# A change to a kernel

A Trainium2 kernel in Tile. Each change is traced through the code before it is run; then its result is given, and at the end why.

## The inputs

From the reference program:

~~~python
D_MODEL = 1024
BATCH = 1
SEQ = 1024
DEPTH = 2
CTX_LEN = 256
GRID_W = 64
D_MIX = D_MODEL
EPS = 1e-6
A_HEADS = 4
A_DK = 128
A_DV = 128
A_QK_WIDTH = A_HEADS * A_DK
A_WIDTH = A_HEADS * A_DV
A_CONV = 5
A_CHUNK = 64
B_HEADS = 4
B_NOPE = 64
B_ROPE = 32
B_V = 64
B_Q_LORA = 192
B_KV_LORA = 128
B_WIDTH = B_HEADS * B_V
B_QBLOCK = 128
ROPE_THETA = 10000.0
C_WIDTH = D_MIX - A_WIDTH - B_WIDTH
C_CONV = 3
IN_SIZES = (A_QK_WIDTH, A_QK_WIDTH, A_WIDTH, A_WIDTH, 2 * A_HEADS, 2 * A_HEADS,
            B_Q_LORA, B_KV_LORA + B_ROPE, B_WIDTH,
            C_WIDTH, C_WIDTH, C_WIDTH, C_WIDTH)
N_IN = sum(IN_SIZES)
kernel_name = "hybrid_parallel_heads_dit_block"
F32 = jnp.float32
_drawn_inputs = setup_inputs
def setup_inputs(seed: int = 0) -> dict:
    key = jax.random.key(seed)
    ks = jax.random.split(key, 20)
    nrm = lambda k, shape, s: jax.random.normal(k, shape, F32) * s
    x = nrm(ks[0], (BATCH, SEQ, D_MODEL), 1.0)
    c = nrm(ks[1], (BATCH, D_MODEL), 1.0)
    ctx = nrm(ks[2], (BATCH, CTX_LEN, D_MODEL), 1.0)
    c_ctx = nrm(ks[3], (D_MODEL,), 1.0)
    w_ada = nrm(ks[4], (DEPTH, D_MODEL, 3 * D_MODEL), 0.5 * D_MODEL ** -0.5)
    b_ada = nrm(ks[5], (DEPTH, 3 * D_MODEL), 0.02)
    norm_g = 1.0 + nrm(ks[6], (DEPTH, D_MODEL), 0.1)
    w_in = nrm(ks[7], (DEPTH, D_MODEL, N_IN), D_MODEL ** -0.5)
    gdn_conv = nrm(ks[8], (DEPTH, A_CONV, 2 * A_QK_WIDTH + A_WIDTH), A_CONV ** -0.5)
    gdn_a_log = jnp.log(jax.random.uniform(ks[9], (DEPTH, 2, A_HEADS), F32, 1.0, 16.0))
    dt = jnp.exp(jax.random.uniform(ks[10], (DEPTH, 2, A_HEADS), F32, math.log(1e-3), math.log(1e-1)))
    gdn_dt_bias = dt + jnp.log(-jnp.expm1(-dt))
    gdn_norm_g = 1.0 + nrm(ks[11], (DEPTH, A_DV), 0.1)
    mla_q_norm_g = 1.0 + nrm(ks[12], (DEPTH, B_Q_LORA), 0.1)
    mla_w_qb = nrm(ks[13], (DEPTH, B_Q_LORA, B_HEADS * (B_NOPE + B_ROPE)), B_Q_LORA ** -0.5)
    mla_kv_norm_g = 1.0 + nrm(ks[14], (DEPTH, B_KV_LORA), 0.1)
    mla_w_kvb = nrm(ks[15], (DEPTH, B_KV_LORA, B_HEADS * (B_NOPE + B_V)), B_KV_LORA ** -0.5)
    conv_w = nrm(ks[16], (DEPTH, C_CONV, C_WIDTH), C_CONV ** -0.5)
    w_out = nrm(ks[17], (DEPTH, D_MIX, D_MODEL), D_MIX ** -0.5)
    final_norm_g = 1.0 + nrm(ks[18], (D_MODEL,), 0.1)
    return {"x": x, "c": c, "ctx": ctx, "c_ctx": c_ctx, "w_ada": w_ada, "b_ada": b_ada,
            "norm_g": norm_g, "w_in": w_in, "gdn_conv": gdn_conv, "gdn_a_log": gdn_a_log,
            "gdn_dt_bias": gdn_dt_bias, "gdn_norm_g": gdn_norm_g, "mla_q_norm_g": mla_q_norm_g,
            "mla_w_qb": mla_w_qb, "mla_kv_norm_g": mla_kv_norm_g, "mla_w_kvb": mla_w_kvb,
            "conv_w": conv_w, "w_out": w_out, "final_norm_g": final_norm_g}
def setup_inputs(seed=0):
    import zlib
    import numpy as np
    out = dict(_drawn_inputs(seed))
    spreads = {}
    factors = {'ctx': 4.294,
     'c_ctx': 5.896,
     'gdn_norm_g': 2.864,
     'mla_q_norm_g': 8.0,
     'mla_w_qb': 4.418,
     'mla_kv_norm_g': 8.0}
    for name, (base, spread) in spreads.items():
        noise = np.random.default_rng([zlib.crc32(name.encode()), seed]).standard_normal(out[name].shape)
        drawn = base * np.exp(spread * noise) if base else spread * noise
        out[name] = __import__('jax').numpy.asarray(drawn.astype(out[name].dtype))
    for name, factor in factors.items():
        out[name] = (out[name] * factor).astype(out[name].dtype)
    return out
~~~

## The kernel

This version passes the check below. Parts that the changes do not touch are left out, as marked.

~~~python
from contextlib import ExitStack
import concourse.bass as bass
import concourse.tile as tile
from concourse import mybir
from concourse._compat import with_exitstack
F32 = mybir.dt.float32
F32R = mybir.dt.float32r
ACTF = mybir.ActivationFunctionType
ALU = mybir.AluOpType
AX = mybir.AxisListType
D = 1024
KD = 8
NT = 10
NX = 8
TOK = 1280
EPS = 1e-6
O_Q, O_K, O_V, O_ZA, O_AB, O_ZB, O_H, O_BG, O_CG, O_ZC = 0, 512, 1024, 1536, 2048, 2416, 2672, 2928, 3184, 3440
N_AB = 368
C_ID, C_SUM, C_UP, C_LO, C_ONE, C_COS, C_SIN, C_END = 0, 128, 160, 288, 416, 544, 672, 800
GROUPS = ((0, 512), (512, 512), (1024, 256))
SEGS = ((0, 2, 1024), (1024, 1030, 256))
PADW = 1288
# ... lines 23 to 43 left out
):
    nc = tc.nc
    DEPTH = w_ada.shape[0]
    sb = ctx.enter_context(tc.tile_pool(name="sb", bufs=1))
    ps = ctx.enter_context(tc.tile_pool(name="ps", bufs=1, space=bass.MemoryType.PSUM))
    dr = ctx.enter_context(tc.tile_pool(name="dr", bufs=1, space=bass.MemoryType.DRAM))
    BUFS = {"B16": 7, "B4": 2, "W8": 2, "T5": 5, "P4": 4, "P2": 7, "sm": 4, "h5": 2, "br": 1, "st": 8}
    def st(shape, tag, dtype=F32, name=None):
        return sb.tile(shape, dtype, tag=tag, name=name or tag, bufs=BUFS[tag])
    def const(shape, name, dtype=F32):
        return sb.tile(shape, dtype, tag=name, name=name, bufs=1)
    def bank():
        return ps.tile([128, 512], F32, tag="b", name="bank", bufs=8)
    def dram(shape, name):
        return dr.tile(shape, F32, tag=name, name=name, bufs=1)
    V, A, P, T, S = nc.vector, nc.scalar, nc.gpsimd, nc.tensor, nc.sync
    def bc(ap, n):
        return ap.unsqueeze(2).to_broadcast([ap.shape[0], ap.shape[1], n])
    def split(raw, hi, lo, eng=V):
        A.activation(out=hi, in_=raw, func=ACTF.Copy)
        eng.tensor_tensor(out=lo, in0=raw, in1=hi.bitcast(F32), op=ALU.subtract)
    def copy_a(out, in_):
        A.activation(out=out, in_=in_, func=ACTF.Copy)
    def mm3(outp, pairs):
        n = len(pairs)
        for q, (lh, rh) in enumerate(pairs):
            ins = T.matmul(outp, lhsT=lh, rhs=rh, start=q == 0, stop=q == n - 1)
        return ins
    def queue_behind(ins, before):
        tc.add_manual_dep(ins.ins, before.ins.name, mybir.DependencyInfo(mybir.DependencyClass.NoSync, mybir.DependencyReason.DATA), reason="order")
    class Sched:
        def __init__(self):
            self.now = 0.0
            self.lanes = []
        def add(self, *gens):
            for g in gens:
                self.lanes.append([self.now, g])
        def pool(self, gens, width):
            it = iter(gens)
            def worker():
                for g in it:
                    yield from g
            self.add(*[worker() for _ in range(width)])
        def tick(self, dt):
            self.now += dt
            for lane in list(self.lanes):
                if lane[0] <= self.now:
                    d = next(lane[1], self)
                    if d is self:
                        self.lanes.remove(lane)
                    else:
                        lane[0] = self.now + (3.0 if d is None else d)
        def until(self, cond):
            n = 0
            while not cond():
                self.tick(1.0)
                n += 1
                assert n < 3000
    sch = Sched()
    class Flags(dict):
        def put(self, key, delay=0.0):
            self[key] = sch.now + delay
        def ok(self, *keys):
            return all(k in self and self[k] <= sch.now for k in keys)
    ccol = st([128, 2, KD], "sm", name="ccol")
    S.dma_start(out=ccol, in_=cvec)
# ... lines 110 to 144 left out
    LY = [dict(A2=const([128, 2, KD], f"A2{l}"), B2=const([128, 2, KD], f"B2{l}"), col=const([128, 102], f"col{l}"),
               gate=dram([2, D], f"gate_d{l}")) for l in range(DEPTH)]
    def vectors(l):
        S.dma_start(out=LY[l]["col"], in_=vecs[l])
    csum = cst[:, C_SUM:C_SUM + 32]
    class Ada:
        def __init__(self, l, thirds):
            self.l, self.thirds, self.y = l, thirds, LY[l]
            self.pc = None
        def load(self, third, q, k4, wa):
            c0 = third * 1024 + 256 * q
            S.dma_start(out=wa, in_=w_ada[self.l, 512 * k4:512 * k4 + 512, c0:c0 + wa.shape[2]].rearrange("(k p) f -> p k f", p=128))
        def mm(self, k4, wa, pm):
            for r in range(4):
                T.matmul(pm[32 * r:32 * r + 32, 0:256], lhsT=csl[:, 4 * k4 + r, :], rhs=wa[:, r, :],
                         start=k4 == 0, stop=k4 == 1, tile_position=(0, 32 * r))
        def bias(self, q):
            c0 = 2048 + 256 * q
            brow = st([2, 256], "br", name="brow")
            S.dma_start(out=brow, in_=b_ada[self.l, c0:c0 + 256].partition_broadcast(2))
            return brow
# ... lines 166 to 180 left out
            def row(c0):
                return cols[:, c0 + 2 * q:c0 + 2 * q + 2].unsqueeze(1).to_broadcast([128, 2, 2])
# ... lines 183 to 185 left out
        def lane(self):
            todo = [(t, q, k4) for t in self.thirds for q in range(4) for k4 in range(2)]
            def get(n):
                wa = st([128, 4, 256], "P4", name="wa")
                self.load(*todo[n], wa)
                return wa
            for n, (t, q, k4) in enumerate(todo):
                if k4 == 0:
                    brow = self.bias(q) if t == 2 else None
# ... lines 195 to 201 left out
    def x_src(l, i):
        if l:
            return xs_d[i]
        return x[0, i * 128:(i + 1) * 128, :] if i < NX else ctx_in[0, (i - NX) * 128:(i - NX + 1) * 128, :]
    def alloc_h(g):
        n = GROUPS[g][1]
        if g < 2:
            return tuple(st([128, KD, n], "B16", F32R, name=f"h_{w}") for w in ("hi", "lo"))
        hc = st([128, 2, KD, n], "B16", F32R, name="h_c")
        return hc[:, 0], hc[:, 1]
    def grp(i):
        return 0 if i < 4 else (1 if i < 8 else 2)
    def load_x(l, i):
        xt = st([128, D], "T5", name="xt")
        S.dma_start(out=xt, in_=x_src(l, i))
        return xt
    def x_norm(xt, dst=None, tag="P4"):
        s2 = st([128, 1], "st", name="s2")
        jk = st([128, D], tag, name="jk")
        A.activation(out=jk, in_=xt, func=ACTF.Square, accum_out=s2)
        P.tensor_scalar(s2, s2, 1.0 / D, EPS, ALU.mult, ALU.add)
        P.tensor_tensor(s2, s2, nhalf[:, 0:1], ALU.pow)
        dst = jk if dst is None else dst
        V.tensor_scalar(dst, xt, s2, None, ALU.mult)
        return dst
    def h_tile(l, i, xn, h):
        y = LY[l]
        t = 1 if i >= NX else 0
        off = i * 128 - GROUPS[grp(i)][0]
        for q in range(2):
            pt = bank()
            for k in range(4):
                T.transpose(pt[:, k * 128:(k + 1) * 128], xn[:, (4 * q + k) * 128:(4 * q + k + 1) * 128], ident)
            hm = st([128, 4, 128], "P2", name="hm")
            for k in range(4):
                kk = 4 * q + k
                A.activation(out=hm[:, k], in_=pt[:, k * 128:(k + 1) * 128], func=ACTF.Identity,
                             scale=y["A2"][:, t, kk:kk + 1], bias=y["B2"][:, t, kk:kk + 1])
            hi, lo = (w[:, 4 * q:4 * q + 4, off:off + 128] for w in h)
            V.tensor_copy(out=hi, in_=hm)
            V.tensor_tensor(out=lo, in0=hm, in1=hi.bitcast(F32), op=ALU.subtract)
            yield 1.0
    A.activation(out=csl[:, :, 0:2].rearrange("p k t -> p t k"), in_=ccol, func=ACTF.Silu)
    ad = Ada(0, (0, 1))
    aws = [st([128, 4, 1024], "B16", name="wa0") for _ in range(4)]
    def aw(n):
        t, hf, k4 = n // 4, (n // 2) % 2, n % 2
        ad.load(t, 2 * hf, k4, aws[2 * t + k4][:, :, 512 * hf:512 * hf + 512])
# ... lines 250 to 258 left out
    def load_w(l, c0):
        wr = st([128, KD, 128], "P4", name="wr")
        S.dma_start(out=wr, in_=w_blk[l, (c0 - (O_ZB - O_AB if c0 >= O_ZB else 0)) // 128])
        return wr
    def split_w(wr):
        w = st([128, 2, KD, 128], "W8", F32R, name="w")
        split(wr, w[:, 0], w[:, 1])
        return w
    for l in range(DEPTH):
        last = l == DEPTH - 1
        n_act = NX if last else NT
        col = LY[l]["col"]
        wm, wmf = [], Flags()
        def load_mla(ahead=2):
            wm.extend(st([128, KD, N_AB], "B16", F32R, name=f"wm_{w}") for w in ("hi", "lo"))
            def get(k2):
                wr = st([128, 2, N_AB], "P4", name="wr")
                S.dma_start(out=wr, in_=w_ab[l, :, 2 * k2:2 * k2 + 2])
                return wr
            raws = [get(k2) for k2 in range(ahead)]
            for k2 in range(4):
                yield 2.0
                kk = slice(2 * k2, 2 * k2 + 2)
                split(raws.pop(0), wm[0][:, kk], wm[1][:, kk])
                if k2 + ahead < 4:
                    raws.append(get(k2 + ahead))
            wmf.put(0)
        def rope(dst, i, nh):
            x0, x1 = dst[..., 0::2], dst[..., 1::2]
            t = st([128, 4, 4, 16], "sm", name="rt")
            cb = cos[:, i:i + 1, :].to_broadcast([128, nh, 16])
            sb_ = sin[:, i:i + 1, :].to_broadcast([128, nh, 16])
            P.tensor_tensor(t[:, 0, 0:nh], x0, cb, ALU.mult)
            P.tensor_tensor(t[:, 1, 0:nh], x1, sb_, ALU.mult)
            P.tensor_tensor(t[:, 2, 0:nh], x0, sb_, ALU.mult)
            P.tensor_tensor(t[:, 3, 0:nh], x1, cb, ALU.mult)
            P.tensor_tensor(x0, t[:, 0, 0:nh], t[:, 1, 0:nh], ALU.subtract)
            P.tensor_tensor(x1, t[:, 2, 0:nh], t[:, 3, 0:nh], ALU.add)
        def mla_tile(i):
            off = i * 128 - GROUPS[grp(i)][0]
            h_hi, h_lo = hg[grp(i)]
            pm = bank()
            mm3(pm[:, 0:N_AB], [(lh[:, k, off:off + 128], rh[:, k, :]) for lh, rh in ((h_hi, wm[0]), (h_lo, wm[0]), (h_hi, wm[1]))
                                for k in range(KD)])
            V.tensor_copy(out=ab[:, i, :], in_=pm[:, 0:16])
# ... lines 304 to 306 left out
            s1 = st([128, 2], "st", name="s1")
            for q, (a0, a1) in enumerate(((0, 192), (192, 320))):
                A.activation(out=jk[:, 0:a1 - a0], in_=ml[:, a0:a1], func=ACTF.Square, scale=float(a1 - a0) ** -0.5, accum_out=s1[:, q:q + 1])
            P.tensor_scalar(s1, s1, 1.0, EPS, ALU.mult, ALU.add)
            P.tensor_tensor(s1, s1, nhalf[:, 0:2], ALU.pow)
            for q, (a0, a1) in enumerate(((0, 192), (192, 320))):
                V.tensor_scalar(ml[:, a0:a1], ml[:, a0:a1], s1[:, q:q + 1], None, ALU.mult)
            if i < NX:
                rope(ml[:, 320:352].unsqueeze(1), i, 1)
            S.dma_start(out=mla_d[i], in_=ml)
        def to_rows(src, slot):
            pr = bank()
            T.transpose(pr[0:80, 0:128], src, ident)
            rr = st([80, 128], "sm", name="rr")
            copy_a(rr, pr[0:80, 0:128])
            S.dma_start(out=row_d[slot], in_=rr)
# ... lines 323 to 364 left out
        def segs(n_tok):
            return [s for s in SEGS if s[0] < n_tok]
        def parts(n_tok):
            return [(g, t0, n, 2 + t0 if g < 2 else 1030) for g, (t0, n) in enumerate(GROUPS) if t0 < n_tok]
        class Block:
            def __init__(self, c0, n_tok, post0, post1=None):
                self.c0, self.n_tok, self.post0, self.post1 = c0, n_tok, post0, post1
                self.ps = {}
            def load(self):
                self.wr = load_w(l, self.c0)
            def split(self):
                self.w = split_w(self.wr)
            def mm(self, g):
                t0, n = GROUPS[g]
                pb = bank()
                for q, (wi, hi) in enumerate(((0, 0), (0, 1), (1, 0))):
                    for k in range(KD):
                        T.matmul(pb[:, 0:n], lhsT=self.w[:, wi, k, :], rhs=hg[g][hi][:, k, :], start=q + k == 0, stop=q == 2 and k == KD - 1)
                    sch.tick(0.0034 * n)
                self.ps[g] = pb
        def borders(pad):
            for a0, a1 in ((0, 2), (1026, 1030), (1286, 1288)):
                P.memset(pad[:, a0:a1], 0.0)
        def conv(pad, taps, hi):
            acc = st([128, PADW], "T5", name="acc")
            r = len(taps) // 2
            A.activation(out=acc[:, 2:hi], in_=pad[:, 2:hi], func=ACTF.Copy, scale=col[:, taps[r]:taps[r] + 1])
            for t, ci in enumerate(taps):
                if t != r:
                    V.scalar_tensor_tensor(out=acc[:, 2:hi], in0=pad[:, 2 + t - r:hi + t - r], scalar=col[:, ci:ci + 1],
                                           in1=acc[:, 2:hi], op0=ALU.mult, op1=ALU.add)
            return acc
        KQ = {}
        def kq(nm, h, i):
            if i < NX:
                return KQ[nm][0][:, h, i * 128:(i + 1) * 128]
            return KQ[nm][1][:, h, (i - NX) * 128:(i - NX + 1) * 128]
        def conv_block(nm, h):
            n_tok = 1024 if (last and nm == "q") else TOK
            hi = 1026 if n_tok == 1024 else 1286
            base = {"q": 0, "k": 4, "v": 8}[nm] + h
# ... lines 406 to 422 left out
            def src(i):
                if nm != "v":
                    return kq(nm, h, i)
                o = 2 + i * 128 if i < NX else 1030 + (i - NX) * 128
                return hold["acc"][:, o:o + 128]
# ... lines 428 to 460 left out
                    def bco_rows():
                        bt = st([128, 2, NT, 4], "h5", name="bt")
                        P.tensor_copy(out=bt, in_=bco.rearrange("p i (d h) -> p d i h", d=2))
                        yield 12.0
                        to_rows(bt.rearrange("p d i h -> p (d i h)"), 2)
                        prepped.put("rows", 4.0)
# ... lines 467 to 476 left out
            def post_g(b, g):
                t0, n = GROUPS[g]
                if "z" not in hold:
                    hold["z"] = st([128, TOK], "T5", name="zs")
                A.activation(out=hold["z"][:, t0:t0 + n], in_=b.ps[g][:, 0:n], func=ACTF.Silu)
                if t0 + n == n_tok_a:
                    S.dma_start(out=dst[j, :, 0:n_tok_a], in_=hold["z"][:, 0:n_tok_a])
            def post0(b):
                for g, _, _, _ in parts(n_tok_a):
                    post_g(b, g)
# ... lines 487 to 518 left out
        def prep(i):
# ... lines 520 to 524 left out
            E = st([128, 4, 128], "P2", name="E")
# ... lines 526 to 531 left out
            M = st([128, 4, 128], "P2", name="M")
# ... lines 533 to 542 left out
        def prep_q(i):
            E = st([128, 4, 128], "P2", name="Eq")
# ... lines 545 to 559 left out
        def base_inverse(bt, tiles):
# ... lines 561 to 571 left out
            L = st([128, 32, 32], "T5", name="L")
# ... lines 573 to 575 left out
            N = Mb
# ... lines 577 to 591 left out
        def merge(i, bt, tl):
            while not based.ok(bt):
                yield 1.0
            M = st([128, 4, 128], "P2", name="Mm")
# ... lines 596 to 599 left out
            Z = tt[:, 1024:1152].rearrange("p (h c) -> p h c", h=4)
            N = st([128, 2, 4, 128], "P4", name="N")
# ... lines 602 to 643 left out
            for h in range(4):
                for d in range(2):
                    a, e = 64 * d, 64 * (1 - d)
                    T.matmul(z23[e:e + 64, h, :], lhsT=M[a:a + 64, h, e:e + 64], rhs=nt6[a:a + 64, h, :],
                             start=True, stop=True, tile_position=(a, e))
            A.activation(out=Z2, in_=z23, func=ACTF.Copy, scale=-1.0)
            yield
            n23 = bank()[:, 0:256].rearrange("p (h c) -> p h c", h=4)
            for h in range(4):
                for d in range(2):
                    a, e = 64 * d, 64 * (1 - d)
                    T.matmul(n23[a:a + 64, h, :], lhsT=Z2[e:e + 64, h, :], rhs=N[e:e + 64, d, h, e:e + 64],
                             start=True, stop=True, tile_position=(e, a))
            for d in range(2):
                a, e = 64 * d, 64 * (1 - d)
# ... lines 659 to 663 left out
        def run_blocks(blocks, hooks):
            n = len(blocks)
            for q in range(n):
                if q in hooks:
                    hooks[q]()
                b = blocks[q]
                for n_g, (g, _, w, _) in enumerate(parts(b.n_tok)):
                    b.mm(g)
                    if n_g == 0 and q > 1 and blocks[q - 2].post1:
                        blocks[q - 2].post1(blocks[q - 2])
                if q + 2 < n:
# ... lines 675 to 707 left out
        def kv_lane(i):
            while len(merged) < NT:
                yield 1.0
            if "c" not in qkv:
                qkv["c"] = [st([128, TOK], "T5", F32R, name=f"ckv{w}") for w in range(2)]
                qkv["pe"] = st([128, TOK], "T5", name="pes")
# ... lines 714 to 726 left out
        act = [i for i in (8, 9, 0, 1, 2, 3, 4, 5, 6, 7) if i < n_act]
        qgs = [g for g in (2, 0, 1) if g < 2 or not last]
        QA, Q = {}, {}
        def q_rows(g):
# ... lines 731 to 752 left out
        def q_head(g, h):
# ... lines 754 to 756 left out
            pq = bank()[:, 0:n]
            mm3(pq, [(wq[:, 0, h], qa[:, 0, 0:n]), (wq[:, 0, h], qa[:, 1, 0:n]), (wq[:, 1, h], qa[:, 0, 0:n]),
                     (wq[:, 2, h], qb[:, 0:n]), (wq[:, 3, h], qb[:, 0:n])])
            qt = st([128, 2, 512], "P4", F32R, name="qt")
            hi, lo = qt[:, 0, 0:n], qt[:, 1, 0:n]
            w = 96 if rot is None else 64
            copy_a(hi[0:w], pq[0:w])
            V.tensor_tensor(out=lo[0:w], in0=pq[0:w], in1=hi[0:w].bitcast(F32), op=ALU.subtract)
            if rot is not None:
                r1 = st([128, 512], "P2", name="r1")
                r2 = st([128, 512], "P2", name="r2")
# ... lines 768 to 770 left out
                copy_a(hi[64:96], r1[64:96])
                P.tensor_tensor(lo[64:96], r1[64:96], hi[64:96].bitcast(F32), ALU.subtract)
            Q[g, h] = dict(qt=qt)
        z2 = [z_block(O_ZA, j, za_d) for j in range(2)]
        bl = [conv_block(nm, h) for nm in ("k", "q") for h in range(4)]
        bl += [c_block(j, q) for j in range(2) for q in range(4)]
        bl += [conv_block("v", h) for h in range(4)]
        bl += [z_block(O_ZA, j, za_d) for j in range(2, 4)] + [z_block(O_ZB, j, zb_d) for j in range(2)]
        todo = [8, 9] * last + [i for i in range(NT) if i < NX or not last]
        def mla_next():
            i = todo.pop(0)
            mla_tile(i)
            sch.tick(3.7)
        def fill(cond):
            while not cond():
                if todo and wmf.ok(0) and hdone.ok(todo[0]):
                    mla_next()
                else:
                    sch.tick(1.0)
                    assert sch.now < 1e4, (l, todo, hdone, wmf)
        free = Flags()
        def adas():
            yield from Ada(l, (2,)).lane()
            if not last:
                yield from Ada(l + 1, (0, 1)).lane()
            free.put("ada")
        if l == 0:
            def x_lane(i):
                xt = load_x(0, i)
                yield 5.0
                x_norm(xt, xt)
                yield 2.0
                if grp(i) not in hg:
                    hg[grp(i)] = alloc_h(grp(i))
                yield from h_tile(0, i, xt, hg[grp(i)])
                hdone.put(i, 1.0)
            ml = load_mla(4)
            x4.append(load_x(0, 1))
            next(ml)
            x4 += [load_x(0, i) for i in range(2, 4)]
            S.dma_start(out=cst[:, C_UP:C_END], in_=cst_in[:, C_UP:C_END])
            ends = []
            for t in (0, 1):
                for hf in range(2):
                    pms = [bank(), bank()]
                    for k4 in range(2):
# ... lines 817 to 819 left out
                        if k4 == 0:
                            for e in ends:
                                next(e, None)
                    ends = [ad.close(t, 2 * hf + j, pms[j]) for j in range(2)]
                    for e in ends:
                        next(e)
                    if t == 1 and hf == 0:
                        x_norm(x4[0], x4[0], "T5")
            for e in ends:
                next(e, None)
            next(ml)
            next(ml)
            hg[0] = alloc_h(0)
            for i in range(4):
                for j in ((1, 2), (3,), (), ())[i]:
                    x_norm(x4[j], x4[j], "T5")
                for _ in h_tile(0, i, x4[i], hg[0]):
                    next(ml, None)
                hdone.put(i)
                if i == 1:
# ... lines 840 to 859 left out
        bl[1].load()
        if not last:
            for b in z2:
                b.mm(1)
                b.post_g(b, 1)
            fill(lambda: hdone.ok(8, 9))
        for q, b in enumerate(z2):
            g = parts(n_tok_a)[-1][0]
            b.mm(g)
            bl[q].split()
            b.post_g(b, g)
        bl[2].load()
        if not last:
            vectors(l + 1)
        fill(lambda: not todo)
        def start_prep_q():
            def lane():
                for i in range(n_act):
                    yield from prep_q(i)
                free.put("q")
            sch.add(lane())
        def start_prep():
            sch.pool([prep(i) for bt in batches for i in bt], 1)
        def start_base():
            def bases():
                for bt in range(3):
                    yield from base_inverse(bt, batches[bt])
            sch.add(bases())
        def start_merge():
            todo_m = list(merges)
            def worker(first):
                while todo_m:
                    if first or (len(based) == 3 and free.ok("ada", "q")):
                        yield from todo_m.pop(0)
                    else:
                        yield 1.0
            sch.add(worker(True), worker(False))
        def start_kv():
            sch.pool([kv_lane(i) for i in range(NT)], 3)
        sch.add(gates_())
        if last:
            sch.add(adas())
        run_blocks(bl, {4: start_prep, 5: start_base, 9: start_prep_q, 8: start_merge, 21: start_kv})
# ... lines 903 to 907 left out
        vt = st([128, 8, 512], "B16", name="vt")
        vx = vt[:, 0:5].rearrange("p a (b f) -> p (a b) f", b=2)
        def v_tile(i):
            cs = slice(i * 128, (i + 1) * 128)
            pv = bank()
            wv = wk[:, :, 256:512]
            mm3(pv[:, 0:256], ((ckv[0][:, cs], wv[:, 0]), (ckv[1][:, cs], wv[:, 0]), (ckv[0][:, cs], wv[:, 1])))
            copy_a(vx[:, i], pv[:, 0:256])
        def k_pair(h0):
            ws = wk[:, :, 64 * h0:64 * h0 + 128]
            for g in (2, 0, 1):
                t0, n = GROUPS[g]
                cs = slice(t0, t0 + n)
                pk = bank()
                mm3(pk[:, 0:n], ((ws[:, 0], ckv[0][:, cs]), (ws[:, 0], ckv[1][:, cs]), (ws[:, 1], ckv[0][:, cs])))
                for r in range(2):
                    h = h0 + r
                    hi, lo = (kh[:, h, cs], kl[:, h, cs]) if g < 2 else (kc[:, 0, h, :], kc[:, 1, h, :])
                    pr = pk[64 * r:64 * r + 64, 0:n]
                    copy_a(hi[0:64], pr)
                    V.tensor_tensor(out=lo[0:64], in0=pr, in1=hi[0:64].bitcast(F32), op=ALU.subtract)
                    copy_a(hi[64:97], pes[64:97, cs])
                    (V if h < 2 else P).tensor_tensor(out=lo[64:96], in0=pes[64:96, cs], in1=hi[64:96].bitcast(F32), op=ALU.subtract)
        def a_keys(g):
            return [8, 9] if g == 2 else list(range(NT))
        def key_tile(h, kt):
            if kt < NX:
                return kh[:, h, kt * 128:(kt + 1) * 128], kl[:, h, kt * 128:(kt + 1) * 128]
            return kc[:, 0, h, (kt - NX) * 128:(kt - NX + 1) * 128], kc[:, 1, h, (kt - NX) * 128:(kt - NX + 1) * 128]
        def a_max(u):
            g = u["g"]
            m = GROUPS[g][1] // 128
            nm = u["nm"] = st([128, 8], "st", name="nm")
            for j in range(m):
                for r in range(2):
                    h = 2 * u["pair"] + r
                    mx = st([128, 4], "st", name="mx")
                    for gk, (t0, n) in enumerate(GROUPS):
                        if g == 2 and gk < 2:
                            continue
                        pb = bank()
                        T.matmul(pb[:, 0:n], lhsT=Q[g, h]["qt"][0:96, 0, j * 128:(j + 1) * 128],
                                 rhs=kh[0:96, h, t0:t0 + n] if gk < 2 else kc[0:96, 0, h, :], start=True, stop=True)
                        V.tensor_reduce(mx[:, gk:gk + 1], pb[:, 0:n], AX.X, ALU.max)
                        if gk < 2:
                            yield
                    V.tensor_reduce(nm[:, r * m + j:r * m + j + 1], mx[:, 2 if g == 2 else 0:3], AX.X, ALU.max, negate=True)
                    yield
        def a_shift(u):
            m = GROUPS[u["g"]][1] // 128
            pn = bank()
            T.transpose(pn[0:2 * m, 0:128], u["nm"][:, 0:2 * m], ident)
            rw = st([8, 128], "h5", F32R, name="rw")
            copy_a(rw[0:2 * m], pn[0:2 * m, 0:128])
            for r, gh in enumerate(heads(u)):
                S.dma_start(out=Q[gh]["qt"][96:97, 0, 0:128 * m].bitcast(F32).rearrange("p (j t) -> p j t", j=m), in_=rw[r * m:(r + 1) * m].bitcast(F32))
        def a_scores(u, kts, filler):
            g, pair = u["g"], u["pair"]
            n = GROUPS[g][1]
            pts = [st([128, 2, 512], "T5", name="probT") for _ in range(2)]
            for kk, kt in enumerate(kts):
                for r in range(2):
                    h = 2 * pair + r
                    qt = Q[g, h]["qt"]
                    hi, lo = key_tile(h, kt)
                    pb = bank()[:, 0:n]
                    u["last"] = mm3(pb, [(hi[0:97], qt[0:97, 0, 0:n]), (hi[0:96], qt[0:96, 1, 0:n]), (lo[0:96], qt[0:96, 0, 0:n])])
                    A.activation(out=pts[r][:, kk, 0:n], in_=pb, func=ACTF.Exp)
                    sch.tick(0.0014 * n)
                    filler()
            return pts
        def a_pv(u, kts, pts, after=None):
            g, pair = u["g"], u["pair"]
            n = GROUPS[g][1]
            keys = a_keys(g)
            if "po" not in u:
                u["po"] = bank()
            with tc.high_priority(offset=400):
                for kk, kt in enumerate(kts):
                    for r in range(2):
                        hh = 2 * pair + r
                        ins = T.matmul(u["po"][64 * r:64 * r + 64, 0:n], lhsT=vx[:, kt, hh * 64:hh * 64 + 64], rhs=pts[r][:, kk, 0:n],
                                 start=kt == keys[0], stop=kt == keys[-1], tile_position=(0, 64 * r))
                        if after is not None:
                            queue_behind(ins, after)
            for r in range(2):
                acc = vt[:, 5 + r, 0:n]
                ab_ = [pts[r][:, kk, 0:n] for kk in range(2)]
                if kts[0] == keys[0]:
                    ins = [(ab_[0], ab_[1])]
                else:
                    ins = [(acc, ab_[0]), (acc, ab_[1])]
                for a0, a1 in ins:
                    if r:
                        P.tensor_tensor(acc, a0, a1, ALU.add)
                    else:
                        V.tensor_tensor(out=acc, in0=a0, in1=a1, op=ALU.add)
        def a_out(u):
            g, pair = u["g"], u["pair"]
            t0, n = GROUPS[g]
            zb = st([128, 512], "P2", name="zb")[:, 0:n]
            S.dma_start(out=zb, in_=zb_d[pair, :, t0:t0 + n])
            yield 1.5
            sm = bank()[:, 0:n]
            for r in range(2):
                T.matmul(sm[64 * r:64 * r + 64], lhsT=cst[:, C_ONE:C_ONE + 64], rhs=vt[:, 5 + r, 0:n], start=True, stop=True,
                         tile_position=(0, 64 * r))
            rc = vt[:, 7, 0:n]
            V.reciprocal(out=rc, in_=sm)
            V.tensor_tensor(out=rc, in0=u["po"][:, 0:n], in1=rc, op=ALU.mult)
            P.tensor_tensor(zb, zb, rc, ALU.mult)
            S.dma_start(out=bx_d[pair, :, t0:t0 + n], in_=zb)
        order = ([8, 9] + list(range(8)), [9, 8] + list(range(7, -1, -1)))
        ring = [st([128, 8, 4, 128], "B16", name=f"ring{q}") for q in range(2)]
        rpos = {"n": 0}
        def rslot():
            rpos["n"] = (rpos["n"] + 1) % 14
            return ring[rpos["n"] // 8][:, rpos["n"] % 8]
        seen = {}
        recurred = Flags()
        def recur(d):
            Sd = ring[1][:, 6 + d]
            def load(i):
                ld = {}
                for nm, src in (("vr", vr_d[i]), ("n", nn_d[i, :, d]), ("kt", kt_d[i])):
                    ld[nm] = rslot()
                    S.dma_start(out=ld[nm], in_=src)
                if i < n_act:
                    ld["qk"] = rslot()
                    S.dma_start(out=ld["qk"], in_=qk_d[i, :, d])
                    if i != order[d][0]:
                        ld["qd"] = rslot()
                        S.dma_start(out=ld["qd"], in_=row_d[1, i * 8 + g0:i * 8 + g0 + 4, :].partition_broadcast(128))
                return ld
            g0 = 4 * d
            nxt = None
            for s, i in enumerate(order[d]):
                if nxt is None:
                    while not merged.ok(i):
                        yield 1.0
                    nxt = load(i)
                    yield 3.0
                ld = nxt
                nxt = None
                need_o = i < n_act
                qd = ld.get("qd")
                X = ld["vr"]
                if s:
                    p3 = bank().rearrange("p (h f) -> p h f", h=4)
                    for h in range(4):
                        T.matmul(p3[:, h], lhsT=kq("k", h, i), rhs=Sd[:, h], start=True, stop=True)
                    for h in range(4):
                        V.scalar_tensor_tensor(out=X[:, h], in0=p3[:, h], scalar=negeg[:, i, g0 + h:g0 + h + 1], in1=X[:, h],
                                               op0=ALU.mult, op1=ALU.add)
                    if need_o:
                        qsrc = KQ["q"][0][:, :, i * 128:(i + 1) * 128] if i < NX else KQ["q"][1][:, :, (i - NX) * 128:(i - NX + 1) * 128]
                        P.tensor_tensor(qd, qd, qsrc, ALU.mult)
                    yield 2.8
                v3 = bank().rearrange("p (h f) -> p h f", h=4)
                for h in range(4):
                    T.matmul(v3[:, h], lhsT=ld["n"][:, h], rhs=X[:, h], start=True, stop=True)
                vd = st([128, 4, 128], "P2", name="vd")
                V.tensor_tensor(out=vd, in0=v3, in1=bc(bd[:, i, g0:g0 + 4], 128), op=ALU.mult)
                if need_o:
                    vv = ld["vr"]
                    for h in range(4):
                        A.activation(out=vv[:, h], in_=v3[:, h], func=ACTF.Copy, scale=bco[:, i, g0 + h:g0 + h + 1])
                yield 2.6
                d3 = bank().rearrange("p (h f) -> p h f", h=4)
                for h in range(4):
                    T.matmul(d3[:, h], lhsT=ld["kt"][:, h], rhs=vd[:, h], start=True, stop=True)
                if need_o:
                    o3 = bank().rearrange("p (h f) -> p h f", h=4)
                    for h in range(4):
                        if s:
                            T.matmul(o3[:, h], lhsT=qd[:, h], rhs=Sd[:, h], start=True, stop=False)
                        T.matmul(o3[:, h], lhsT=ld["qk"][:, h], rhs=vv[:, h], start=not s, stop=True)
                if s:
                    for h in range(4):
                        V.scalar_tensor_tensor(out=Sd[:, h], in0=Sd[:, h], scalar=gtot[:, i, g0 + h:g0 + h + 1], in1=d3[:, h],
                                               op0=ALU.mult, op1=ALU.add)
                else:
                    V.tensor_copy(out=Sd, in_=d3)
                if need_o:
                    ot = st([128, 4, 128], "P2", name="ot")
                    if i in seen:
                        S.dma_start(out=ot, in_=o_d[i])
                        V.tensor_tensor(out=ot, in0=o3, in1=ot, op=ALU.add)
                    else:
                        copy_a(ot, o3)
                    S.dma_start(out=o_d[i], in_=ot)
                    seen[i] = True
                if s + 1 < NT and merged.ok(order[d][s + 1]):
                    nxt = load(order[d][s + 1])
                yield 2.0
            recurred.put(d)
        sch.add(recur(0), recur(1))
        units = [dict(g=g, pair=p) for g in qgs for p in range(2)]
        def heads(u):
            return [(u["g"], 2 * u["pair"] + r) for r in range(2)]
        def warm(u, vs):
            for g, h in heads(u):
                q_head(g, h)
            sch.tick(2.4)
            mg = a_max(u)
            for i in vs:
                for _ in range(2):
                    next(mg, None)
                v_tile(i)
                sch.tick(0.8)
            for _ in mg:
                sch.tick(0.25)
            a_shift(u)
        k_pair(0)
        sch.tick(1.7)
        sch.until(lambda: qgs[0] in QA)
        warm(units[0], range(8 if last else NT))
        k_pair(2)
        sch.tick(1.7)
        if last:
            for i in (8, 9):
                v_tile(i)
            sch.tick(0.8)
        else:
            warm(units[1], ())
# ... lines 1133 to 1137 left out
        def load_wo():
            while not recurred.ok(0, 1):
                yield 1.0
            for nm, src in (("gate_x", LY[l]["gate"][0]), ("gate_c", final_norm_g if last else LY[l]["gate"][1])):
                gates.append(st([128, D], "B4", name=nm))
                S.dma_start(out=gates[-1], in_=src.partition_broadcast(128))
            for q in range(2):
                wh = st([128, KD, 512], "B16", F32R, name="wo_hi")
                wl = st([128, KD, 512], "B16", F32R, name="wo_lo")
                yield from load_wo_half(q, wh, wl)
                wo.append((wh, wl))
            wof.put(0, 3.0)
        def load_wo_half(q, wh, wl):
            for k in range(KD):
                wr = st([128, 512], "P2", name="wr")
                S.dma_start(out=wr, in_=w_out[l, 128 * k:128 * k + 128, 512 * q:512 * q + 512])
                yield 1.5
                split(wr, wh[:, k], wl[:, k], P)
                yield 1.5
        def finish(i):
# ... lines 1158 to 1186 left out
            for q in range(2):
                pw = bank()
                wh, wl = wo[q]
                mm3(pw, [(mix[:, a_, k], w_[:, k]) for a_, w_ in ((0, wh), (1, wh), (0, wl)) for k in range(KD)])
                cs = slice(512 * q, 512 * q + 512)
                tm = st([128, 512], "P2", name="tm")
                V.tensor_tensor(out=tm, in0=pw, in1=gates[0 if i < NX else 1][:, cs], op=ALU.mult)
                V.tensor_tensor(out=xt[:, cs], in0=xt[:, cs], in1=tm, op=ALU.add)
                if last:
                    if q == 0:
                        sf = st([128, 2], "st", name="sf")
                    A.activation(out=tm, in_=xt[:, cs], func=ACTF.Square, scale=D ** -0.5, accum_out=sf[:, q:q + 1])
            if not last:
                S.dma_start(out=xs_d[i], in_=xt)
                return
            V.scalar_tensor_tensor(out=sf[:, 0:1], in0=sf[:, 0:1], scalar=EPS, in1=sf[:, 1:2], op0=ALU.add, op1=ALU.add)
            P.tensor_tensor(sf[:, 0:1], sf[:, 0:1], nhalf[:, 0:1], ALU.pow)
            for q in range(2):
                cs = slice(512 * q, 512 * q + 512)
                V.scalar_tensor_tensor(out=xt[:, cs], in0=xt[:, cs], scalar=sf[:, 0:1], in1=gates[1][:, cs], op0=ALU.mult, op1=ALU.mult)
                S.dma_start(out=out[0, i * 128:(i + 1) * 128, cs], in_=xt[:, cs])
        done, hdone, zpre = {}, Flags(), []
        fg = [finish(i) for i in act]
        hg.clear()
        def ahead(q):
            for lag in (2, 1, 0):
                if 0 <= q - lag < n_act:
                    next(fg[q - lag], None)
        def h_lane(i, nl):
            xn = x_norm(done[i], done[i] if i in act[6:9] else None)
            yield 2.0
            while grp(i) == 1 and not wof.ok(1):
                yield 1.0
            if grp(i) not in hg:
                hg[grp(i)] = alloc_h(grp(i))
            yield from h_tile(nl, i, xn, hg[grp(i)])
            hdone.put(i, 1.0)
        sch.add(load_wo())
        prev = None
        for x_, u in enumerate(units):
            keys = a_keys(u["g"])
            steps = [keys[q:q + 2] for q in range(0, len(keys), 2)]
            nxt = units[x_ + 1] if (1 if last else 2) <= x_ + 1 < nu else None
            if nxt:
                mg = a_max(nxt)
            def filler():
                if nxt and (len(steps) == 1 or 1 <= q <= 3):
                    for _ in range(6 if len(steps) == 1 else 2):
                        if next(mg, u) is not u:
                            sch.tick(0.25)
            for q, kts in enumerate(steps):
                if nxt and q == 0:
                    sch.until(lambda: nxt["g"] in QA)
                    for gh in heads(nxt):
                        q_head(*gh)
                    sch.tick(2.4)
                    if nxt["pair"] == 1 and nxt["g"] == 0:
                        sch.add(q_rows(1))
                if nxt and q == 4:
                    a_shift(nxt)
                pts = a_scores(u, kts, filler)
                if prev:
                    a_pv(*prev, after=u["last"])
                    if prev[0] is not u:
                        sch.add(a_out(prev[0]))
                        for gh in heads(prev[0]):
                            Q.pop(gh)
                    sch.tick(0.0035 * GROUPS[prev[0]["g"]][1])
                prev = (u, kts, pts)
                if nxt and len(steps) == 1:
                    for _ in mg:
                        pass
                    a_shift(nxt)
                if x_ == nu - 1 and q in (1, 3):
                    sch.until(lambda: len(recurred) == 2)
                    ahead(q // 2)
        a_pv(*prev)
        sch.add(a_out(prev[0]))
        Q.clear()
        ahead(2)
        sch.tick(1.8)
        sch.until(lambda: wof.ok(0))
        for q in range(3, n_act + 3):
            ahead(q)
            next(fg[q - 3], None)
            if q < n_act + 2:
                sch.tick(10.4)
            if last:
                continue
            if q > n_act:
                zpre.append(split_w(zr))
            if n_act <= q < n_act + 2:
                zr = load_w(l + 1, O_ZA + 128 * (q - n_act))
            if q == n_act + 2:
                wof.put(1)
            sch.add(h_lane(act[q - 3], l + 1))
_OUTS = [((1, 1024, 1024), 'float32')]
def _constants():
    import numpy as np
    a = np.zeros((128, C_END), np.float32)
    a[:, C_ID:C_ID + 128] = np.eye(128)
    a[:, C_UP:C_UP + 128] = np.triu(np.ones((128, 128)))
    a[:, C_LO:C_LO + 128] = np.tril(np.ones((128, 128)))
    a[:, C_ONE:C_ONE + 128] = 1.0
    r = np.repeat(np.arange(16), 64).astype(np.float32)
    w = np.tile(np.arange(64), 16).astype(np.float32)
# ... lines 1293 to 1301 left out
def _layout(inputs):
# ... lines 1303 to 1311 left out
    rows[:, 76] = np.tile(inputs["mla_q_norm_g"][:, 128:192], (1, 2))
# ... lines 1313 to 1330 left out
def kernel(**inputs):
    import numpy as _np
    import concourse.bacc as _bacc
    import concourse.tile as _tile
    from concourse import mybir as _mybir
    from concourse.bass_utils import run_bass_kernel_spmd as _run
    nc = _bacc.Bacc("TRN2", target_bir_lowering=False, num_devices=1)
    arrays, args = {}, []
    for name, a in _layout(inputs).items():
        arrays[f"in_{name}_dram"] = a
        args.append(nc.dram_tensor(f"in_{name}_dram", a.shape, _mybir.dt.from_np(a.dtype), kind="ExternalInput").ap())
    for i, (shape, dtype) in enumerate(_OUTS):
        dt = _mybir.dt.from_np(_np.dtype(dtype))
        args.append(nc.dram_tensor(f"out_{i}_dram", shape, dt, kind="ExternalOutput").ap())
    with _tile.TileContext(nc, schedule_with_timeline_sim=True) as tc:
        kernel_body(tc, *args)
    r = _run(nc, [arrays], core_ids=[0])
# ... lines 1348 to 1350 left out
~~~

## The check

Each version is built for the chip and then run in the instruction-level simulator with its race detector on. The run must end, and the outputs must be finite and agree with the reference within bounds. A version can fail by a data race, a semaphore race, a deadlock, NaN or inf, wrong values, a read of memory that it has not written, or a refusal by the build. The simulator fills memory that was never written with NaN and refuses most reads of bytes that still belong to an earlier tile. Tile gives a tile its slot at its first write; tiles of one tag take their slots in the order in which the code first writes them, while other ready work may be reordered; a deadlock over slots is found when the kernel is built.

## Change 1, to the kernel above

~~~diff
--- before.py
+++ after.py
@@ -67,10 +67,7 @@
     def mm3(outp, pairs):
         n = len(pairs)
         for q, (lh, rh) in enumerate(pairs):
-            ins = T.matmul(outp, lhsT=lh, rhs=rh, start=q == 0, stop=q == n - 1)
-        return ins
-    def queue_behind(ins, before):
-        tc.add_manual_dep(ins.ins, before.ins.name, mybir.DependencyInfo(mybir.DependencyClass.NoSync, mybir.DependencyReason.DATA), reason="order")
+            T.matmul(outp, lhsT=lh, rhs=rh, start=q == 0, stop=q == n - 1)
     class Sched:
         def __init__(self):
             self.now = 0.0
@@ -971,25 +968,22 @@
                     qt = Q[g, h]["qt"]
                     hi, lo = key_tile(h, kt)
                     pb = bank()[:, 0:n]
-                    u["last"] = mm3(pb, [(hi[0:97], qt[0:97, 0, 0:n]), (hi[0:96], qt[0:96, 1, 0:n]), (lo[0:96], qt[0:96, 0, 0:n])])
+                    mm3(pb, [(hi[0:97], qt[0:97, 0, 0:n]), (hi[0:96], qt[0:96, 1, 0:n]), (lo[0:96], qt[0:96, 0, 0:n])])
                     A.activation(out=pts[r][:, kk, 0:n], in_=pb, func=ACTF.Exp)
                     sch.tick(0.0014 * n)
                     filler()
             return pts
-        def a_pv(u, kts, pts, after=None):
+        def a_pv(u, kts, pts):
             g, pair = u["g"], u["pair"]
             n = GROUPS[g][1]
             keys = a_keys(g)
             if "po" not in u:
                 u["po"] = bank()
-            with tc.high_priority(offset=400):
-                for kk, kt in enumerate(kts):
-                    for r in range(2):
-                        hh = 2 * pair + r
-                        ins = T.matmul(u["po"][64 * r:64 * r + 64, 0:n], lhsT=vx[:, kt, hh * 64:hh * 64 + 64], rhs=pts[r][:, kk, 0:n],
-                                 start=kt == keys[0], stop=kt == keys[-1], tile_position=(0, 64 * r))
-                        if after is not None:
-                            queue_behind(ins, after)
+            for kk, kt in enumerate(kts):
+                for r in range(2):
+                    hh = 2 * pair + r
+                    T.matmul(u["po"][64 * r:64 * r + 64, 0:n], lhsT=vx[:, kt, hh * 64:hh * 64 + 64], rhs=pts[r][:, kk, 0:n],
+                             start=kt == keys[0], stop=kt == keys[-1], tile_position=(0, 64 * r))
             for r in range(2):
                 acc = vt[:, 5 + r, 0:n]
                 ab_ = [pts[r][:, kk, 0:n] for kk in range(2)]
@@ -998,16 +992,13 @@
                 else:
                     ins = [(acc, ab_[0]), (acc, ab_[1])]
                 for a0, a1 in ins:
-                    if r:
-                        P.tensor_tensor(acc, a0, a1, ALU.add)
-                    else:
-                        V.tensor_tensor(out=acc, in0=a0, in1=a1, op=ALU.add)
+                    P.tensor_tensor(acc, a0, a1, ALU.add)
         def a_out(u):
             g, pair = u["g"], u["pair"]
             t0, n = GROUPS[g]
             zb = st([128, 512], "P2", name="zb")[:, 0:n]
             S.dma_start(out=zb, in_=zb_d[pair, :, t0:t0 + n])
-            yield 1.5
+            yield 4.0
             sm = bank()[:, 0:n]
             for r in range(2):
                 T.matmul(sm[64 * r:64 * r + 64], lhsT=cst[:, C_ONE:C_ONE + 64], rhs=vt[:, 5 + r, 0:n], start=True, stop=True,
@@ -1062,7 +1053,7 @@
                     if need_o:
                         qsrc = KQ["q"][0][:, :, i * 128:(i + 1) * 128] if i < NX else KQ["q"][1][:, :, (i - NX) * 128:(i - NX + 1) * 128]
                         P.tensor_tensor(qd, qd, qsrc, ALU.mult)
-                    yield 2.8
+                    yield 3.4
                 v3 = bank().rearrange("p (h f) -> p h f", h=4)
                 for h in range(4):
                     T.matmul(v3[:, h], lhsT=ld["n"][:, h], rhs=X[:, h], start=True, stop=True)
@@ -1072,7 +1063,7 @@
                     vv = ld["vr"]
                     for h in range(4):
                         A.activation(out=vv[:, h], in_=v3[:, h], func=ACTF.Copy, scale=bco[:, i, g0 + h:g0 + h + 1])
-                yield 2.6
+                yield 3.0
                 d3 = bank().rearrange("p (h f) -> p h f", h=4)
                 for h in range(4):
                     T.matmul(d3[:, h], lhsT=ld["kt"][:, h], rhs=vd[:, h], start=True, stop=True)
@@ -1102,6 +1093,8 @@
                 yield 2.0
             recurred.put(d)
         sch.add(recur(0), recur(1))
+        in_order = tc.manual_schedule(engines={mybir.EngineType.PE})
+        in_order.__enter__()
         units = [dict(g=g, pair=p) for g in qgs for p in range(2)]
         def heads(u):
             return [(u["g"], 2 * u["pair"] + r) for r in range(2)]
@@ -1246,7 +1239,7 @@
                     a_shift(nxt)
                 pts = a_scores(u, kts, filler)
                 if prev:
-                    a_pv(*prev, after=u["last"])
+                    a_pv(*prev)
                     if prev[0] is not u:
                         sch.add(a_out(prev[0]))
                         for gh in heads(prev[0]):
@@ -1264,6 +1257,7 @@
         sch.add(a_out(prev[0]))
         Q.clear()
         ahead(2)
+        in_order.__exit__(None, None, None)
         sch.tick(1.8)
         sch.until(lambda: wof.ok(0))
         for q in range(3, n_act + 3):
~~~

### Trace

1. Hunks in the diff's order.
 - `mm3` no longer returns the last matmul, and `queue_behind` goes.
 - `a_scores` no longer stores `u["last"]`.
 - `a_pv` loses `after`, `tc.high_priority` and the NoSync edges. Its matmuls into bank `u["po"]` keep operands and flags.
 - The running sums `acc = vt[:, 5 + r, 0:n]` go to Pool for both r, where r = 0 was on Vector.
 - `a_out` waits `yield 4.0` in place of 1.5, between the load of `zb` and the matmuls that read `vt[:, 5 + r]`.
 - `recur` yields 3.4 in place of 2.8 and 3.0 in place of 2.6.
 - `tc.manual_schedule(engines={PE})` is entered after the `recur` lanes are added and left after `ahead(2)`.
 - The call becomes `a_pv(*prev)`.

2. Are removed names still used? The printed readers of `u["last"]`, `queue_behind` and the result of `mm3` were the call `a_pv(*prev, after=u["last"])`, `a_pv` and `a_scores`, and all changed together. Other printed `mm3` calls drop the result. The removed edges were NoSync, so they carried queue order only. The data order of `pts` and `po` comes from Tile's access tracking, and the Trainium skill (PSUM) states that matmul writes land in issue order.

3. Can the in-order Tensor queue starve on slots? Score matmuls of a step write four banks, read by Scalar into `pts`; the PV matmuls come next in the text. T5 has 5 slots and two steps of `pts` use four. In the last unit a `finish` tile may add to this, with its lines left out. The PV matmuls of the previous step are traced after the scores, where the old `queue_behind` also put them. Four score banks plus up to two `po` banks leave two of 8. No printed line gives a cycle. Whether the context manager has further rules is not shown.

4. Is the Pool add legal? `acc` and `ab_` are slices of `vt` (tag B16) and `probT` (tag T5), all in SBUF and F32. Pool touches no PSUM here. Both r use separate rows, 5 and 6, so their sums stay apart. This closes on `vt = st([128, 8, 512], "B16", name="vt")`.

5. Do the `recur` yields move a producer past a consumer? The state `Sd`, the slots in `ld` and `X` are local to each d. The ring shared by both directions has 14 entries, and each load takes at most 5. Each step loads the next one at its end, so two directions hold at most 10 current entries. The two directions advance with equal yields, though wait times can differ. The slower yields change both directions alike, and `recurred` is awaited by `sch.until(lambda: len(recurred) == 2)` before `ahead`. For `o_d`, `seen[i]` is set at the same point as the store. No fault follows here.

6. `a_out` shares buffers across units: rows 5 and 6 of `vt` belong to no unit. The first step of a unit overwrites them, since `kts[0] == keys[0]` selects `ins = [(ab_[0], ab_[1])]`. Tile orders accesses as traced, so `a_out(prev)` has to be traced before the next unit's first `a_pv`. The question is whether 4.0 still fits in that window.

7. A unit boundary with both groups at n = 512. At q = 0 of the new unit, `a_pv(*prev)` finishes the old unit and `sch.add(a_out(prev[0]))` adds a lane due now. `sch.tick(0.0035 * 512)` is 1.792; it runs the first segment, and the lane is next due at t + 4.0, where t is the time after that tick. At q = 1, `a_scores` makes 2 x 2 ticks of 0.0014 * 512 = 0.7168, in total 2.867. Then `a_pv` writes rows 5 and 6.

8. Middle unit, with `nxt` set: at q = 1 `filler` steps `mg` twice per call with a tick of 0.25 each. A group of 512 gives m = 4, two r and three yields each, 24 in all, so all 8 requests at q = 1 succeed. That adds 2.0. After three trips the time is 3 x 1.2168 = 3.65, and the fourth 0.7168 takes it to 4.37, past 4.0. `a_out` is traced before the overwrite. These boundaries close.

9. First units of layer 0, n = 256: `a_out(u0)` is due 4.0 after the tick of 0.896. Unit 2 at q = 0 then does `sch.tick(2.4)` and four ticks of 0.7168, in total 5.27, before `a_pv(u1)`. This closes too. `a_out(u1)` falls under step 8.

10. Last unit: `nxt` is None, because there is no unit after it and the guard `x_ + 1 < nu` must keep `units[x_ + 1]` in range. `filler` does nothing. At q = 1 the time since t is 2.867, below 4.0. With the old 1.5 it ran at the third tick, 2.15. No other line between ticks: `sch.until` for `x_ == nu - 1` stands after `a_pv`, and the lanes printed that can be live there (`recur`, `load_wo`) do not call `sch.tick`. `q_rows` is partly left out, but its last use is needed earlier, through `QA`.

11. So `a_pv(u_last, first kts)` is traced first: Pool writes `vt[:, 5]` and `vt[:, 6]` with the last unit's sums over key tiles 0 and 1. The next `sch.tick(1.792)` brings the time to 4.66, and only then does `a_out(units[-2])` trace its ones-matmul on `rhs=vt[:, 5 + r, 0:n]`. Tile faithfully orders this as a read of the new bytes. There is no race; the denominator is another head pair's sum over 256 of 1280 keys. It occurs on every schedule, in both layers, for group 1, pair 0.

12. Is that finite? The scores are shifted by the maximum over all keys, through row 96 written by `a_shift`. The true sum therefore contains a term near 1, but a sum over key tiles 0 and 1 need not. The factors `mla_q_norm_g` 8, `mla_w_qb` 4.418 and `mla_kv_norm_g` 8 give q elements near 35 and k elements near 8. Over 64 dims the dot has a spread near 2260, or about 230 if scaled by 96 ** -0.5 (the scaling lines are left out). fp32 exp is zero below about -104. With a spread of 230, the largest of 256 keys lies more than 104 below the largest of 1280 for a good share of the queries.

13. For those queries `sm` is 0, `V.reciprocal` gives inf, `po * inf` gives inf or NaN, and it goes through `zb` to `bx_d` and into the output projection of layer 0. Had every sum stayed large enough for a finite reciprocal and a finite product with `po`, the outcome would be finite wrong values.

14. Weighing: the late read in `a_out` is certain on every schedule. Zero denominators make inf the expected first symptom, in layer 0; plain wrong values are the alternative, and the in-order queue is a lesser risk for a deadlock at build. The forecast is inf or NaN.

Verdict before the run: it produces NaN or inf (chance of passing: 6 in 100).

### Result

The version produced NaN or inf.

~~~text
NonfiniteError: vt_5652 has 30784 nonfinite elements, 46.97265625%
~~~

## Trying a fix

Steps 10 to 13 found this. `vt_5652` is `vt`; 30784 of 65536 elements, 46.97%, fits `rc = vt[:, 7, 0:n]` at n = 512, the reciprocal of zero sums. The wait must end within the last unit's 2.867, so `yield 4.0` is the line to shorten.

~~~diff
--- before.py
+++ after.py
@@ -999,5 +999,5 @@
             zb = st([128, 512], "P2", name="zb")[:, 0:n]
             S.dma_start(out=zb, in_=zb_d[pair, :, t0:t0 + n])
-            yield 4.0
+            yield 2.5
             sm = bank()[:, 0:n]
             for r in range(2):
~~~

With 2.5 the last unit's fourth score tick, at 2.867, traces `a_out` before `a_pv` rewrites rows 5 and 6. Middle units reach 3.15 by their third trip's successor, and the 256-wide boundary has 5.27, so these close too. Tag `P2` and the banks keep their counts, and `zb` and `po` are released earlier than with 4.0. The remaining risk is a fault in the in-order Tensor queue or the slower `recur` lanes that the nonfinite value hid; a pass is likely. Chance of passing: 86 in 100.

The patched version passed the check.

The run confirms that a wait of 2.5 in `a_out`, with the rest of change 1 kept, passes the check; the patched version was not run on a chip. The patch cures the fault and gives up 1.5 of the longer wait. Its margin is 2.867 - 2.5 = 0.367, and no line makes the overwrite of rows 5 and 6 wait until `a_out` is traced. The forecast's "3.15 by their third trip's successor" is wrong: 3.15 is the third trip's own score tick, 2 x 1.2168 + 0.7168.

## Why change 1 failed

Tile keeps a read and a write of the same bytes in traced order, so traced order fixes which sums a read of `vt[:, 5 + r]` gets. In the code only the wait, against the ticks up to the overwrite, decides that order. Before the change, `yield 1.5` put the read at the last unit's third score tick, 2.15, ahead of the overwrite. A chip would divide by the same wrong sums (not run).

The trace in hindsight. Step 11 decided it, on the counts of steps 7 and 10; step 8 rightly clears the boundaries with `nxt` (4.37 against 4.0), and step 9 the first units (5.27). Step 12 estimated the score spread with the scaling lines left out; the 46.97% nonfinite elements fit about that share of denominators that are zero or too small to invert. Step 3's doubt about the in-order Tensor queue is answered for the build and the simulator, since the patched version keeps `manual_schedule` and the same PV order. Step 13's path through `zb` to `bx_d` is not shown by the message, which stops at `vt`.

To carry over. When a delay in a software-scheduled lane grows, or the ticks beside it shrink, sum the ticks up to the next overwrite of each shared row the lane still has to read, and do it for the last unit too, where a filler that also ticks is absent.
